# A change to a kernel

A Trainium2 kernel in Tile. Each change is traced through the code before it is run; then its result is given, and at the end why.

## The inputs

From the reference program:

~~~python
D_MODEL = 1024
BATCH = 1
SEQ = 2048
DEPTH = 2
GRID_W = 64
CTX_LEN = 256
HEAD_DIM = 64
BLOCK_Q = 128
ROPE_THETA = 10000.0
EPS = 1e-6
NEG_INF = -1e30
A_HEADS = 8
A_KV_HEADS = 2
B_HEADS = 8
NA_ROWS = 8
NA_COLS = 16
C_HEADS = 4
D_HEADS = 8
D_KV_HEADS = 2
D_WINDOW = 128
MIX_EVEN = (A_HEADS + B_HEADS) * HEAD_DIM
MIX_ODD = C_HEADS * 2 * HEAD_DIM + D_HEADS * HEAD_DIM
EVEN_SPLITS = (A_HEADS * HEAD_DIM, A_KV_HEADS * HEAD_DIM, A_KV_HEADS * HEAD_DIM,
               B_HEADS * HEAD_DIM, B_HEADS * HEAD_DIM, B_HEADS * HEAD_DIM, MIX_EVEN)
ODD_SPLITS = (C_HEADS * 2 * HEAD_DIM, C_HEADS * 2 * HEAD_DIM, C_HEADS * 2 * HEAD_DIM,
              D_HEADS * HEAD_DIM, D_KV_HEADS * HEAD_DIM, D_KV_HEADS * HEAD_DIM, MIX_ODD)
IN_EVEN = sum(EVEN_SPLITS)
IN_ODD = sum(ODD_SPLITS)
N_EVEN = (DEPTH + 1) // 2
N_ODD = DEPTH // 2
SCALE = HEAD_DIM ** -0.5
kernel_name = 'hybrid_prefix_dit_block'
_drawn_inputs = setup_inputs
def setup_inputs(seed: int = 0) -> dict:
    key = jax.random.key(seed)
    ks = jax.random.split(key, 17)
    f32 = jnp.float32
    def nrm(k, shape, s):
        return jax.random.normal(k, shape, f32) * s
    return {
        'x': nrm(ks[0], (BATCH, SEQ, D_MODEL), 1.0),
        'c': nrm(ks[1], (BATCH, D_MODEL), 1.0),
        'ctx': nrm(ks[2], (BATCH, CTX_LEN, D_MODEL), 1.0),
        'c_ctx': nrm(ks[3], (D_MODEL,), 1.0),
        'w_mod': nrm(ks[4], (DEPTH, D_MODEL, 3 * D_MODEL), 0.5 * D_MODEL ** -0.5),
        'b_mod': nrm(ks[5], (DEPTH, 3 * D_MODEL), 0.02),
        'w_in_even': nrm(ks[6], (N_EVEN, D_MODEL, IN_EVEN), D_MODEL ** -0.5),
        'w_out_even': nrm(ks[7], (N_EVEN, MIX_EVEN, D_MODEL), MIX_EVEN ** -0.5),
        'a_q_norm': 1.0 + nrm(ks[8], (N_EVEN, HEAD_DIM), 0.02),
        'a_k_norm': 1.0 + nrm(ks[9], (N_EVEN, HEAD_DIM), 0.02),
        'b_rpb': nrm(ks[10], (N_EVEN, B_HEADS, 2 * NA_ROWS - 1, 2 * NA_COLS - 1), 0.1),
        'w_in_odd': nrm(ks[11], (N_ODD, D_MODEL, IN_ODD), D_MODEL ** -0.5),
        'w_out_odd': nrm(ks[12], (N_ODD, MIX_ODD, D_MODEL), MIX_ODD ** -0.5),
        'c_lambda': nrm(ks[13], (N_ODD, 4, HEAD_DIM), 0.1),
        'c_subln': 1.0 + nrm(ks[14], (N_ODD, 2 * HEAD_DIM), 0.02),
        'd_sinks': nrm(ks[15], (N_ODD, D_HEADS), 0.5),
        'final_norm': 1.0 + nrm(ks[16], (D_MODEL,), 0.02),
    }
def setup_inputs(seed=0):
    import zlib
    import numpy as np
    out = dict(_drawn_inputs(seed))
    spreads = {}
    factors = {'ctx': 3.459,
     'b_mod': 4.96,
     'a_q_norm': 8.0,
     'a_k_norm': 8.0,
     'b_rpb': 42.059,
     'c_lambda': 8.0,
     'c_subln': 37.469,
     'd_sinks': 64.0,
     'final_norm': 8.107}
    for name, (base, spread) in spreads.items():
        noise = np.random.default_rng([zlib.crc32(name.encode()), seed]).standard_normal(out[name].shape)
        drawn = base * np.exp(spread * noise) if base else spread * noise
        out[name] = jnp.asarray(drawn.astype(out[name].dtype))
    for name, factor in factors.items():
        out[name] = (out[name] * factor).astype(out[name].dtype)
    return out
~~~

## The kernel

This version passes the check below. Parts that the changes do not touch are left out, as marked.

~~~python
import math
from contextlib import ExitStack
import concourse.bass as bass
import concourse.tile as tile
from concourse import mybir
from concourse.masks import make_identity
F32 = mybir.dt.float32
F16 = mybir.dt.float16
AF = mybir.ActivationFunctionType
ALU = mybir.AluOpType
AX = mybir.AxisListType
PSUM = bass.MemoryType.PSUM
DRAM = bass.MemoryType.DRAM
P = 128
DM = 1024
NLAT = 2048
NCTX = 256
NTOK = NLAT + NCTX
NT = NTOK // P
NPAIR = NT // 2
HD = 64
NIN = 3328
EPS = 1e-6
NEG = -1e30
LNP = math.log(16.0)
T15 = 2.0 ** 15
LAM0 = 0.8 - 0.6 * math.exp(-0.3)
class Build:
    rate0, rate1 = 0.69, 0.53
    lag = 3
    evac_act = True
    lvec = (4, 1)
    def __init__(self, ctx, nc, tc, I, out):
        self.ctx, self.nc, self.tc, self.I, self.out = ctx, nc, tc, I, out
        self.flip = 0
        self.consts()
    def pool(self, stack, name, bufs=1, space=None):
        kw = {} if space is None else {"space": space}
        return stack.enter_context(self.tc.tile_pool(name=name, bufs=bufs, **kw))
    def mm(self, out, l, r, s=True, e=True, skip=False):
        self.nc.tensor.matmul(out=out, lhsT=l, rhs=r, start=s, stop=e, skip_group_check=skip)
    def consts(self):
        nc, I = self.nc, self.I
        cp = self.cp = self.pool(self.ctx, "const")
        dp = self.dp = self.pool(self.ctx, "scratch", space=DRAM)
        self.idf = cp.tile([P, P], F32, name="idf")
        make_identity(nc, self.idf)
        self.idh = cp.tile([P, P], F16, name="idh")
        make_identity(nc, self.idh)
        self.ones = cp.tile([P, P], F32, name="ones")
        nc.vector.memset(self.ones, 1.0)
        self.mhalf = cp.tile([P, 32], F32, name="mhalf")
        nc.vector.memset(self.mhalf, -0.5)
        self.lnp = cp.tile([P, 1], F32, name="lnp")
        nc.vector.memset(self.lnp, LNP)
        self.mod = [cp.tile([P, 24, 2], F32, name=f"mod{l}") for l in range(2)]
        self.sc = [cp.tile([P, 2, 8], F32, name=f"sc{l}") for l in range(2)]
        self.sh = [cp.tile([P, 2, 8], F32, name=f"sh{l}") for l in range(2)]
        self.hn = [cp.tile([P, 1], F32, name=f"hn{l}") for l in range(2)]
        self.F = {}
        self.rope_c = cp.tile([P, 16, HD], F32, name="rope_c")
        self.rope_s = cp.tile([P, 16, HD], F32, name="rope_s")
        self.qk = [dp.tile([26 if l else 26, P, NTOK], F16, name=f"qk{l}") for l in range(2)]
        self.v64 = [dp.tile([10 if l == 0 else 2, P, NT, 129], F16, name=f"v64_{l}") for l in range(2)]
        self.vC = dp.tile([4, P, NT, 257], F16, name="vC")
        self.G = [dp.tile([NTOK, DM], F32, name=f"G{l}") for l in range(2)]
        self.y = [dp.tile([NTOK, DM], F32, name=f"y{l}") for l in range(2)]
        self.x1 = dp.tile([NTOK, DM], F32, name="x1")
    def small(self, name, w=1):
        return self.smp.tile([P, w], F32, name=name, tag=f"s{w}_{name}")
    def powm(self, out, in_, w):
        self.nc.gpsimd.tensor_tensor(out=out, in0=in_, in1=self.mhalf[:, :w], op=ALU.pow)
    def cvecs(self, sp):
        nc, I = self.nc, self.I
        cc = sp.tile([16, P], F32, name="cc")
        nc.sync.dma_start(out=cc[0:8], in_=I["c"].rearrange("o (k p) -> (o k) p", p=P))
        nc.sync.dma_start(out=cc[8:16], in_=I["c_ctx"].rearrange("(k p) -> k p", p=P))
        th = sp.tile([16, P], F32, name="cc_th")
        nc.scalar.activation(out=th, in_=cc, func=AF.Tanh, scale=0.5)
        nc.vector.tensor_scalar(out=cc, in0=cc, scalar1=0.5, scalar2=None, op0=ALU.mult)
        nc.vector.scalar_tensor_tensor(out=th, in0=th, scalar=1.0, in1=cc, op0=ALU.add, op1=ALU.mult)
        ps = self.ptr.tile([P, 512], F32, name="ptr")
        nc.tensor.transpose(out=ps[:, 0:16], in_=th, identity=self.idf[:16, :16])
        self.cT = self.cp.tile([P, 2, 8], F32, name="cT")
        nc.vector.tensor_copy(out=self.cT.rearrange("p a b -> p (a b)"), in_=ps[:, 0:16])
        bm = sp.tile([48, P], F32, name="bm")
        nc.sync.dma_start(out=bm, in_=I["b_mod"].rearrange("l (k p) -> (l k) p", p=P))
        ps2 = self.ptr.tile([P, 512], F32, name="ptr")
        nc.tensor.transpose(out=ps2[:, 0:48], in_=bm, identity=self.idf[:48, :48])
        self.bT = self.cp.tile([P, 48], F32, name="bT")
        nc.vector.tensor_copy(out=self.bT, in_=ps2[:, 0:48])
    def mod_cols(self, l, j, wp):
        nc = self.nc
        wt = wp.tile([P, 8, 256], F32, name="wmod")
        nc.sync.dma_start(out=wt, in_=self.I["w_mod"][l, :, j * 256:(j + 1) * 256].rearrange("(k p) j -> p k j", p=P))
        ps = self.ptr.tile([P, 512], F32, name="ptr")
        for g in range(2):
            for k in range(8):
                self.mm(ps[:, 2 * g:2 * g + 2], wt[:, k, g * P:(g + 1) * P], self.cT[:, :, k], k == 0, k == 7)
        for g in range(2):
            cc = 2 * j + g
            nc.vector.tensor_scalar(out=self.mod[l][:, cc, :], in0=ps[:, 2 * g:2 * g + 2],
                                    scalar1=self.bT[:, 24 * l + cc:24 * l + cc + 1], scalar2=None, op0=ALU.add)
    def mod_scales(self, l):
        nc = self.nc
        sc1 = self.small("sc1", 16)
        nc.vector.tensor_scalar(out=sc1.rearrange("p (a k) -> p k a", a=2), in0=self.mod[l][:, 8:16, :],
                                scalar1=1.0, scalar2=None, op0=ALU.add)
        sq = self.small("sq32", 32)
        nc.vector.scalar_tensor_tensor(out=sq[:, 0:16], in0=sc1, scalar=2048.0, in1=sc1, op0=ALU.mult, op1=ALU.mult)
# ... lines 111 to 121 left out
    def norm_from_sum(self, part, norm, rnorm):
        nc = self.nc
        ps = self.ptr.tile([P, 512], F32, name="ptr")
        self.mm(ps[:, 0:1], self.ones, part)
        n2 = self.small("n2")
        nc.vector.tensor_scalar(out=n2, in0=ps[:, 0:1], scalar1=1e-24, scalar2=None, op0=ALU.max)
        self.powm(rnorm, n2, 1)
        nc.vector.tensor_tensor(out=norm, in0=n2, in1=rnorm, op=ALU.mult)
    def rows(self, src, p, t):
        return src[(2 * p + t) * P:(2 * p + t + 1) * P, :]
    def src_rows(self, l, p, t):
        if l:
            return self.rows(self.x1, p, t)
        if p < NPAIR - 1:
            return self.I["x"][0, (2 * p + t) * P:(2 * p + t + 1) * P, :]
        return self.I["ctx"][0, t * P:(t + 1) * P, :]
    def hT_load(self, l, p):
# ... lines 139 to 141 left out
        for t in range(2):
            xt = self.xp.tile([P, DM], F32, name="xt", bufs=4)
            nc.sync.dma_start(out=xt, in_=self.src_rows(l, p, t))
            junk = self.xp.tile([P, DM], F16, name="xjunk", bufs=1)
# ... lines 146 to 154 left out
    def hT_make(self, l, p, xn, hp):
        nc = self.nc
        hT = hp.tile([P, 8, 2, 256], F16, name=f"hT{p}")
        a = 1 if p == NPAIR - 1 else 0
        for kk in range(4):
            ps = self.pmm.tile([P, 512], F32, name="pmm")
# ... lines 161 to 165 left out
            tf = self.xp.tile([P, 2, 256], F32, name="hf32")
# ... lines 167 to 175 left out
    def split_w(self, key, src, ncol, wp, tag):
        nc = self.nc
        st = self.wst.tile([P, 8, ncol], F32, name="wst")
        nc.sync.dma_start(out=st, in_=src.rearrange("(k p) j -> p k j", p=P))
        tiles = [wp.tile([P, 2, ncol], F16, name=f"{tag}", tag=tag) for _ in range(8)]
# ... lines 181 to 185 left out
        norm = self.cp.tile([P, 1], F32, name=f"F_{key}")
# ... lines 187 to 196 left out
    def project(self, hT, W):
        ps = self.pmm.tile([P, 512], F32, name="pmm")
        for t in range(2):
            o = ps[:, t * 256:(t + 1) * 256]
            sl = slice(t * P, (t + 1) * P)
            for k in range(8):
                self.mm(o, hT[:, k, 0, sl], W[k][:, 0], k == 0, False)
                self.mm(o, hT[:, k, 0, sl], W[k][:, 1], False, False)
                self.mm(o, hT[:, k, 1, sl], W[k][:, 0], False, k == 7)
                if k % 2:
                    yield ps
    def to_qk(self, l, p, nh, unit0, HL):
        self.deferred.append((l, p, nh, unit0, HL))
    def run_deferred(self):
        for d in self.deferred:
            self.qk_out(*d)
        self.deferred = []
    def qk_out(self, l, p, nh, unit0, HL):
        nc = self.nc
        ps = self.ptr.tile([P, 512], F32, name="ptr").bitcast(F16)
# ... lines 217 to 220 left out
        st = self.tp.tile([P, 4, 256], F16, name="qkst")
# ... lines 222 to 228 left out
    def rope(self, src, p, nh, eng_cos, eng_sin):
        nc = self.nc
        C = self.rope_c[:, 2 * p:2 * p + 2].unsqueeze(2).broadcast_to([P, 2, nh, HD])
        t1 = self.tp.tile([P, 2, 4, HD], F32, name="rp1", tag="rp1")
        t2 = self.tp.tile([P, 2, 4, HD], F32, name="rp2", tag="rp2")
# ... lines 234 to 243 left out
    def post_qk(self, l, p, ps, nh, unit0, rope):
# ... lines 245 to 248 left out
        HL = self.tp.tile([P, 2, 4, 2, HD], F16, name="HL")
# ... lines 250 to 257 left out
    def post_qkA(self, p, ps, nh, unit0, gain, key):
        nc = self.nc
        src = ps[:, :].rearrange("p (t x) -> p t x", t=2)[:, :, :nh * HD].rearrange("p t (h d) -> p t h d", d=HD)
        sq = self.tp.tile([P, 2, 4, HD], F32, name="rp2", tag="rp2")
# ... lines 262 to 269 left out
        xg = self.tp.tile([P, 2, 4, HD], F32, name="xg")
# ... lines 271 to 277 left out
        HL = self.tp.tile([P, 2, 4, 2, HD], F16, name="HL")
# ... lines 279 to 281 left out
    def epsA(self, key):
        if not hasattr(self, "_epsA"):
            self._epsA = {}
        if key not in self._epsA:
            nc = self.nc
            e = self.cp.tile([P, 1], F32, name=f"eps_{key}")
# ... lines 288 to 294 left out
    def post_v(self, dst, p, ps, c0, nh, d, h0):
        nc = self.nc
        w = 2 * d + 1
        st = self.vst[w][self.vi % 3]
        self.vi += 1
        src = ps[:, :].rearrange("p (t x) -> p t x", t=2)[:, :, c0:c0 + nh * d].rearrange("p t (h d) -> p h t d", d=d)
        nc.scalar.activation(out=st[:, :nh, :, d:2 * d], in_=src, func=AF.Copy, scale=1.0 / T15)
        for t in range(2):
            nc.vector.scalar_tensor_tensor(out=st[:, :nh, t, 0:d], in0=src[:, :, t], scalar=1.0 / T15,
                                           in1=st[:, :nh, t, d:2 * d], op0=ALU.mult, op1=ALU.subtract)
        nc.sync.dma_start(out=dst[h0:h0 + nh, :, 2 * p:2 * p + 2, :].rearrange("h r t x -> r h t x"), in_=st[:, :nh])
    def post_z(self, l, p, ps, c0, zs, gs):
        nc = self.nc
        th = self.tp.tile([P, 512], F32, name="zth", tag="rp1")
        nc.scalar.activation(out=th, in_=ps, func=AF.Tanh, scale=zs)
        zz = self.tp.tile([P, 512], F32, name="zz", tag="rp2")
        nc.vector.tensor_scalar(out=zz, in0=ps, scalar1=gs, scalar2=None, op0=ALU.mult)
        nc.vector.scalar_tensor_tensor(out=zz, in0=th, scalar=1.0, in1=zz, op0=ALU.add, op1=ALU.mult)
        nc.sync.dma_start(out=self.G[l][p * 256:(p + 1) * 256, c0:c0 + 256].rearrange("(t q) x -> q t x", t=2),
                          in_=zz.rearrange("q (t x) -> q t x", t=2))
    def col(self, name):
        return self.cp.tile([P, 1], F32, name=name)
    def hf(self, l, key, c, name, extra=None):
        nc = self.nc
        t = self.col(name)
        nc.vector.tensor_scalar(out=t, in0=self.F[key], scalar1=self.hn[l], scalar2=c, op0=ALU.mult, op1=ALU.mult)
        if extra is not None:
            nc.vector.tensor_tensor(out=t, in0=t, in1=extra, op=ALU.mult)
        return t
    def t_block(self, Q, qs, segs, parts, W, vs, esc, out, sink=None):
        nc = self.nc
        S = self.pS.tile([P, 1024], F32, name="pS")
        for kh, kl, c, n in segs:
            self.mm(S[:, c:c + n], Q[:, qs], kh, True, False)
            self.mm(S[:, c:c + n], Q[0:64, qs], kl, False, True)
        Sb = self.ap.tile([P, 832], F32, name="Sb")
        ms = self.small("ms", 2)
# ... lines 332 to 346 left out
        Pm = self.ap.tile([P, 832], F32, name="Pm")
        nc.scalar.activation(out=Pm[:, :W], in_=Sb[:, :W], func=AF.Exp, scale=esc[0], bias=nb)
        H = self.ap.tile([P, 832], F16, name="Ph")
        L = self.ap.tile([P, 832], F16, name="Pl")
# ... lines 351 to 355 left out
        PT = self.pT.tile([P, 2, 512], F32, name="pT").bitcast(F16)
        TT = self.ap.tile([P, 2, 896], F16, name="PTs")
# ... lines 358 to 366 left out
        O = self.pO.tile([P, 512], F32, name="pO")
# ... lines 368 to 377 left out
        a = self.ap.tile([P, HD], F32, name="oa")
        nc.scalar.activation(out=a, in_=O[:, 0:64], func=AF.Copy, scale=r)
        nc.vector.scalar_tensor_tensor(out=out, in0=O[:, 64:128], scalar=r, in1=a, op0=ALU.mult, op1=ALU.add)
    def load_k(self, l, unit, pool, rows=64):
        nc = self.nc
        KH = pool.tile([P, NTOK], F16, name="KH")
        KL = pool.tile([65, NTOK], F16, name="KL")
        nc.sync.dma_start(out=KH[0:64], in_=self.qk[l][unit, 0:64])
        nc.sync.dma_start(out=KH[64:128], in_=self.qk[l][unit, 0:64])
        nc.sync.dma_start(out=KL[0:64], in_=self.qk[l][unit, 64:128])
        if rows == 65:
            nc.gpsimd.memset(KL[64:65], T15)
        return KH, KL
    def load_q(self, l, unit, pool):
        Q = pool.tile([P, NTOK], F16, name="Q")
        n = NTOK if l == 0 else NLAT
        self.nc.sync.dma_start(out=Q[:, :n], in_=self.qk[l][unit, :, :n])
        return Q
    def load_v(self, src, h, pool, w=129):
        V = pool.tile([P, NT, w], F16, name="V")
        self.nc.sync.dma_start(out=V, in_=src[h])
        return V
    def segs(self, KH, KL, k0, c0, n):
        r, c = [], c0
        while c < c0 + n:
            w = min(c0 + n, (c // 512 + 1) * 512) - c
            k = k0 + c - c0
            r.append((KH[:, k:k + w], KL[0:64, k:k + w], c, w))
            c += w
        return r
    def b_bias(self, h, esc8):
        nc = self.nc
        raw = self.bp.tile([P, 14, 64], F32, name="braw")
# ... lines 411 to 414 left out
        UE, UI = self.UE, self.UI
# ... lines 416 to 423 left out
    def b_tables(self):
        nc = self.nc
        self.UE = self.bp.tile([P, 22, 64], F32, name="bue")
        self.UI = self.bp.tile([P, 13, 64], F32, name="bui")
        nc.gpsimd.memset(self.UE[:, 0:4], 0.0)
        nc.gpsimd.memset(self.UE[:, 18:22], 0.0)
        nc.gpsimd.memset(self.UI[:, 0:4], 0.0)
    def b_head(self, h, esc, esc8):
        nc = self.nc
        KH, KL = self.load_k(0, 18 + h, self.kp)
        Q = self.load_q(0, 10 + h, self.kp)
        V = self.load_v(self.v64[0], 2 + h, self.kp)
        UE, UI = self.b_bias(h, esc8)
        yb = self.yp.tile([P, NT, HD], F32, name="yb")
        cv = [(V[:, 16], P), (V[:, 17], P)]
        for i in range(18):
# ... lines 440 to 442 left out
            elif 2 <= i <= 13:
                W = 832
# ... lines 445 to 447 left out
            else:
                t0 = 0 if i < 2 else 12
                W = 768
# ... lines 451 to 463 left out
    def a_ctx(self, esc):
        nc = self.nc
        for g in range(2):
            KH, KL = self.load_k(0, 8 + g, self.kp)
            V = self.load_v(self.v64[0], g, self.kp)
            for h in range(4 * g, 4 * g + 4):
                Q = self.load_q(0, h, self.kp)
                yb = self.yp.tile([P, NT, HD], F32, name="yb")
# ... lines 472 to 477 left out
    def d_head(self, g, hq, KV, esc):
        nc = self.nc
        KH, KL, V = KV
        h = 4 * g + hq
        Q = self.load_q(1, 16 + h, self.kp)
        yb = self.yp.tile([P, NT, HD], F32, name="yb")
        sink = self.sinks[:, h:h + 1]
        for i in range(16):
# ... lines 486 to 496 left out
            W = win + 256
# ... lines 498 to 501 left out
    def pipeline(self, blocks):
        prev = None
        for blk, after in blocks:
# ... lines 505 to 508 left out
                    after()
                continue
            next(blk)
            yield True
            if prev is not None:
                yield from self.finish_block(prev)
            prev = (blk, [])
        if prev is not None:
            yield from self.finish_block(prev)
    def finish_block(self, prev):
        next(prev[0])
        yield True
        for _ in prev[0]:
            pass
        for f in prev[1]:
            f()
        yield True
    def r_front(self, l, unit, qb, KH):
        nc = self.nc
        Qt = self.qp.tile([P, 256], F16, name="Qt")
        Q2 = self.qp.tile([65, 256], F16, name="Q2")
        nc.sync.dma_start(out=Qt, in_=self.qk[l][unit, :, qb * 256:(qb + 1) * 256])
        nc.sync.dma_start(out=Q2[0:64], in_=self.qk[l][unit, 0:64, qb * 256:(qb + 1) * 256])
        self.Qcur = (Qt, Q2)
        yield
        Zs = []
        for t in range(2):
            mx = self.small("mx", 5)
            for j in range(5):
                c, n = j * 512, min(512, NTOK - j * 512)
                ps = self.pM.tile([P, 512], F32, name="pM")
                self.mm(ps[:, :n], Qt[:, t * P:(t + 1) * P], KH[:, c:c + n])
                nc.vector.tensor_reduce(out=mx[:, j:j + 1], in_=ps[:, :n], op=ALU.max, axis=AX.X)
                yield
            m = self.small("m")
            nc.vector.tensor_reduce(out=m, in_=mx, op=ALU.max, axis=AX.X)
            Z = self.Z[self.zi % 4]
            self.zi += 1
            nc.vector.tensor_scalar(out=Z[:, 64:65], in0=m, scalar1=-1.0 / T15, scalar2=None, op0=ALU.mult)
            Zs.append(Z)
        yield
        pz = self.pM.tile([P, 512], F32, name="pM")
        for t in range(2):
            self.mm(pz[0:65, t * P:(t + 1) * P], Zs[t], self.idh)
        nc.scalar.copy(out=Q2[64:65], in_=pz[64:65, 0:256])
    def r_scores(self, g, Q, KH, KL, esc):
        nc = self.nc
        Qt, Q2 = Q
        kts = list(range(4 * g, min(4 * g + 4, NT)))
        n = len(kts) * 256
        S = self.pS.tile([P, 1024], F32, name="pS")
        for j, kt in enumerate(kts):
            o = S[:, j * 256:(j + 1) * 256]
            self.mm(o, KH[:, kt * P:(kt + 1) * P], Qt, True, False)
            self.mm(o, KL[:, kt * P:(kt + 1) * P], Q2, False, True)
        Pm = self.wp.tile([P, 1024], F32, name="Pm", bufs=3)
        nc.scalar.activation(out=Pm[:, :n], in_=S[:, :n], func=AF.Exp, scale=esc[0], bias=self.lnp)
        H = self.wp.tile([P, 1024], F16, name="H", bufs=self.lag + 2)
        L = self.wp.tile([P, 1024], F16, name="L", bufs=self.lag + 2)
        nc.scalar.copy(out=H[:, :n], in_=Pm[:, :n])
        eng = nc.vector if g in self.lvec else nc.gpsimd
        eng.tensor_tensor(out=L[:, :n], in0=Pm[:, :n], in1=H[:, :n], op=ALU.subtract)
        return kts, H, L
    def r_values(self, kts, H, L, Ov, V, d):
        for j, kt in enumerate(kts):
            for t in range(2):
                sl = slice(j * 256 + t * P, j * 256 + (t + 1) * P)
                first = kt == 0 and t == 0
                last = kt == NT - 1 and t == 1
                if d == 64:
                    self.mm(Ov[:, t, 0:129], H[:, sl], V[:, kt, :], first, False, True)
                    self.mm(Ov[:, t, 64:129], L[:, sl], V[:, kt, 64:129], False, last, True)
                else:
                    self.mm(Ov[:, t, 0:129], H[:, sl], V[:, kt, 128:257], first, False, True)
                    self.mm(Ov[:, t, 0:128], H[:, sl], V[:, kt, 0:128], False, False, True)
                    self.mm(Ov[:, t, 0:129], L[:, sl], V[:, kt, 128:257], False, last, True)
    def r_phase(self, units, front, back, finish, d, fillers):
        pend, Qs = [], []
        for u in units[:2]:
            for _ in front(u):
                pass
            Qs.append(self.Qcur)
        credit = [0.0] * len(fillers)
        def values():
            u, g, args, V = pend.pop(0)
            if g == 0:
                o = self.pO.tile([P, 512], F32, name="pO")
                self.Ov = o[:, 0:258].rearrange("p (t x) -> p t x", t=2)
            self.r_values(*args, self.Ov, V, d)
            if g == 4:
                finish(u, self.Ov)
        for n, u in enumerate(units):
            Q = Qs.pop(0)
            f = iter(())
            if n + 2 < len(units):
                f = front(units[n + 2])
                next(f)
                Qs.append(self.Qcur)
            KH, KL, V, esc = back(u)
            for g in range(5):
                args = self.r_scores(g, Q, KH, KL, esc)
                for _ in range((3, 3, 2, 2, 3)[g]):
                    next(f, None)
                for i, (filler, rate) in enumerate(fillers):
                    credit[i] += rate
                    while credit[i] >= 1.0:
                        credit[i] -= 1.0
                        filler.step()
                if len(pend) == self.lag:
                    values()
                pend.append((u, g, args, V))
        while pend:
            values()
    def out_pair(self, l, p, y2, W, gate):
        nc = self.nc
        for t in range(2):
            yg = y2[t]
            am = self.small("am")
            nc.vector.tensor_reduce(out=am, in_=yg, op=ALU.max, axis=AX.X, apply_absolute_value=True)
            nc.vector.tensor_scalar(out=am, in0=am, scalar1=1e-30, scalar2=None, op0=ALU.max)
            ar = self.small("ar")
            nc.vector.reciprocal(out=ar, in_=am)
            nc.vector.tensor_scalar(out=yg, in0=yg, scalar1=ar, scalar2=2.0 ** 14, op0=ALU.mult, op1=ALU.mult)
            yield
            yT = self.op.tile([P, 2, 8, P], F16, name="yT")
            for hf in range(2):
                ps = self.pX.tile([P, 512], F32, name="pX")
                for k in range(4):
                    kk = hf * 4 + k
                    nc.tensor.transpose(out=ps[:, k * P:(k + 1) * P], in_=yg[:, kk * P:(kk + 1) * P], identity=self.idf)
                pv = ps[:, :].rearrange("p (k x) -> p k x", x=P)
                nc.scalar.copy(out=yT[:, 0, hf * 4:hf * 4 + 4], in_=pv)
                nc.vector.tensor_tensor(out=yT[:, 1, hf * 4:hf * 4 + 4], in0=pv, in1=yT[:, 0, hf * 4:hf * 4 + 4],
                                        op=ALU.subtract)
                yield
            xo = self.op.tile([P, DM], F32, name="xo")
            nc.sync.dma_start(out=xo, in_=self.src_rows(l, p, t))
            for hf in range(2):
                cs = slice(hf * 512, (hf + 1) * 512)
                ps = self.pX.tile([P, 512], F32, name="pX")
                for k in range(8):
                    self.mm(ps, yT[:, 0, k], W[k][:, 0, cs], k == 0, False)
                    self.mm(ps, yT[:, 0, k], W[k][:, 1, cs], False, False)
                    self.mm(ps, yT[:, 1, k], W[k][:, 0, cs], False, k == 7)
                    if k < 7:
                        yield
                tt = self.op.tile([P, 512], F32, name="ot")
                nc.vector.scalar_tensor_tensor(out=tt, in0=ps, scalar=am, in1=gate()[:, cs], op0=ALU.mult, op1=ALU.mult)
                nc.gpsimd.tensor_tensor(out=xo[:, cs], in0=xo[:, cs], in1=tt, op=ALU.add)
                yield
            if l == 0:
                nc.sync.dma_start(out=self.rows(self.x1, p, t), in_=xo)
            else:
                self.final(p, t, xo)
    def final(self, p, t, xo):
        nc = self.nc
        junk = self.op.tile([P, DM], F16, name="fj", bufs=1)
        ss = self.small("fss")
        nc.scalar.activation(out=junk, in_=xo, func=AF.Square, accum_out=ss)
        nc.vector.tensor_scalar(out=ss, in0=ss, scalar1=1.0 / DM, scalar2=EPS, op0=ALU.mult, op1=ALU.add)
        rs = self.small("frs")
        self.powm(rs, ss, 1)
        nc.vector.scalar_tensor_tensor(out=xo, in0=xo, scalar=rs, in1=self.fn, op0=ALU.mult, op1=ALU.mult)
        nc.sync.dma_start(out=self.out[0, (2 * p + t) * P:(2 * p + t + 1) * P, :], in_=xo)
    def bcast(self, src, n, name, pool):
        t = pool.tile([P, n], F32, name=name)
        self.nc.sync.dma_start(out=t, in_=bass.AP(tensor=src.tensor, offset=src.offset, ap=[[0, P], [1, n]]))
        return t
    def layer_front(self, l, stack):
        nc, I = self.nc, self.I
        w_in = I["w_in_even" if l == 0 else "w_in_odd"][0]
        hp = self.pool(stack, f"hT{l}")
        self.tp = self.pool(stack, f"t{l}", 2)
        self.wst = self.pool(stack, f"wst{l}", 1)
        wp = self.pool(stack, f"w{l}", 16)
        if l == 0:
            chunks = [("qb0", 768), ("kb0", 1280), ("vb0", 1792), ("qb1", 1024), ("kb1", 1536), ("vb1", 2048),
                      ("qa0", 0), ("qa1", 256), ("kva", 512), ("z0", 2304), ("z1", 2560), ("z2", 2816), ("z3", 3072)]
        else:
            chunks = [("kvd", 2048), ("qd0", 1536), ("qd1", 1792), ("qc0", 0), ("qc1", 256), ("kc0", 512), ("kc1", 768),
                      ("vc0", 1024), ("vc1", 1280), ("z0", 2304), ("z1", 2560), ("z2", 2816), ("z3", 3072)]
        xs = ExitStack()
        self.xp = self.pool(xs, f"x{l}", 2)
        if l == 0:
            sp = self.pool(xs, "mods", 1)
            mp = self.pool(xs, "modw", 5)
            self.cvecs(sp)
        xns = {0: self.hT_load(l, 0)}
        W = self.split_w(f"{l}{chunks[0][0]}", w_in[:, chunks[0][1]:chunks[0][1] + 256], 256, wp, "wk")
        if l == 0:
            for j in range(8):
                self.mod_cols(l, j, mp)
# ... lines 701 to 705 left out
        for ci, (name, c0) in enumerate(chunks):
# ... lines 707 to 720 left out
            for p in range(npair):
# ... lines 722 to 745 left out
                elif kind == "qd":
                    self.post_qk(1, p, ps, 4, 16 + 4 * int(name[2]), True)
                elif name == "kvd":
                    self.post_qk(1, p, ps, 2, 24, True)
                    self.post_v(self.v64[1], p, ps, 128, 2, 64, 0)
                elif kind == "qc":
                    self.post_qk(1, p, ps, 4, 4 * int(name[2]), True)
                elif kind == "kc":
                    self.post_qk(1, p, ps, 4, 8 + 4 * int(name[2]), True)
                elif kind == "vc":
                    self.post_v(self.vC, p, ps, 0, 2, 128, 2 * int(name[2]))
# ... lines 757 to 759 left out
            W = Wn
# ... lines 761 to 763 left out
    def front_pools(self, l, s):
        self.pmm = self.pool(s, f"pmm{l}", 2, PSUM)
        self.ptr = self.pool(s, f"ptr{l}", 1, PSUM)
        self.pS = self.pool(s, f"pS{l}", 1, PSUM)
        self.pT = self.pool(s, f"pT{l}", 1, PSUM)
# ... lines 769 to 772 left out
        for w, nh in ((129, 4),) if l == 0 else ((129, 2), (257, 2)):
            self.vst[w] = [vp.tile([P, nh, 2, w], F16, name=f"vst{w}_{i}") for i in range(3)]
            for v in self.vst[w]:
                self.nc.gpsimd.memset(v[:, :, :, w - 1:w], 1.0)
    def attn_pools(self, l, s):
        self.kp = self.pool(s, f"kv{l}")
        self.ap = self.pool(s, f"at{l}", 2)
        self.yp = self.pool(s, f"ya{l}", 2)
    def esc(self, name, l, kq, kk):
        nc = self.nc
        e = self.hf(l, kq, 0.125 * 2.0 ** -30, f"esc_{name}", self.F[kk])
        nc.vector.tensor_tensor(out=e, in0=e, in1=self.hn[l], op=ALU.mult)
        n = self.col(f"nesc_{name}")
        nc.vector.tensor_scalar(out=n, in0=e, scalar1=-1.0, scalar2=None, op0=ALU.mult)
        return e, n
    def interleave(self, front, attn, done, start, rate):
        acc = 0.0
        for st in front:
            if st == "q":
                if start in done:
                    acc += rate
                    while acc >= 1.0:
                        if next(attn, False) is not True:
                            acc = 0.0
                            break
# ... lines 798 to 802 left out
    def dense_kv(self, l, unit, vsrc, h, pool, w, tag):
        nc = self.nc
        KH = pool.tile([P, NTOK], F16, name=f"KH{tag}")
        KL = pool.tile([65, NTOK], F16, name=f"KL{tag}")
# ... lines 807 to 812 left out
        V = pool.tile([P, NT, w], F16, name=f"V{tag}")
        nc.sync.dma_start(out=V, in_=vsrc[h])
        return KH, KL, V
    def layer0(self):
        nc, I = self.nc, self.I
        with ExitStack() as s:
            self.front_pools(0, s)
            gm = []
            for nm in ("a_q_norm", "a_k_norm"):
                g = self.bcast(I[nm], HD, f"g_{nm}", self.cp)
                m = self.col(f"gm_{nm}")
                nc.vector.tensor_reduce(out=m, in_=g, op=ALU.max, axis=AX.X, apply_absolute_value=True)
                nc.vector.tensor_scalar(out=m, in0=m, scalar1=1e-12, scalar2=None, op0=ALU.max)
                r = self.small("gr")
# ... lines 827 to 837 left out
            def blocks():
                for half in range(2):
                    e = self.esc(f"b{half}", 0, f"0qb{half}", f"0kb{half}")
                    e8 = self.col(f"e8_{half}")
                    nc.vector.reciprocal(out=e8, in_=e[0])
                    for h in range(4 * half, 4 * half + 4):
                        yield from self.b_head(h, e, e8)
                assert "kva" in done
                yield from self.a_ctx(self.escA)
            def attn():
                self.attn_pools(0, s)
                self.bp = self.pool(s, "bias")
                self.mask_e = self.bp.tile([P, 64], F32, name="mask_e")
                nc.sync.dma_start(out=self.mask_e, in_=I["mask_e"])
                rp = self.bp.tile([120, 127], F32, name="rp")
                nc.vector.memset(rp, 0.0)
                nc.sync.dma_start(out=rp[:, 48:79], in_=I["b_rpb"].rearrange("o h r c -> (o h r) c"))
                self.rpad = self.dp.tile([120, 64, 127], F32, name="rpad")
                nc.sync.dma_start(out=self.rpad, in_=rp.unsqueeze(1).broadcast_to([120, 64, 127]))
                self.b_tables()
                yield True
                yield from self.pipeline(blocks())
            self.interleave(self.layer_front(0, s), attn(), done, "vb0", self.rate0)
        if self.upto == 1:
            return
        with ExitStack() as s:
            self.smp = self.pool(s, "smA", 6)
            kv = self.pool(s, "kvA")
            wo = self.pool(s, "woA")
            self.back_pools("A", s)
            K = [self.dense_kv(0, 8 + g, self.v64[0], g, kv, 129, g) for g in range(2)]
            filler, bg = Filler(), Filler()
            gates = [None, None]
            def prep():
                with ExitStack() as s2:
                    self.wst = self.pool(s2, "wstA")
                    yield from self.out_weights(0, wo, True)
                for a in range(2):
                    gates[a] = yield from self.gate_row(0, a, self.F["wo0"], wo, f"gate0{a}")
                bg.add(mods())
            def mods():
                with ExitStack() as s2:
                    mp = self.pool(s2, "modA", 2)
                    yield from self.mod_vector(1, mp)
                self.mod_scales(1)
            filler.add(prep())
            cur = {}
            def front(u):
                return self.r_front(0, u[1], u[0], K[u[1] // 4][0])
            def back(u):
                qb, h = u
                if h == 0:
                    ya = [self.yp.tile([P, DM], F32, name=f"ya{t}") for t in range(2)]
                    cur[qb] = ya
                    for t in range(2):
                        nc.sync.dma_start(out=ya[t][:, 512:1024], in_=self.rows(self.y[0], qb, t)[:, 512:1024])
                return K[h // 4] + (self.escA,)
            def finish(u, O):
                qb, h = u
                ya = cur[qb]
                r = self.small("r", 2)
                nc.vector.reciprocal(out=r, in_=O[:, :, 128])
                a = self.wp.tile([P, 2, HD], F32, name="oa", bufs=2)
                for t in range(2):
                    nc.scalar.activation(out=a[:, t], in_=O[:, t, 0:64], func=AF.Copy, scale=r[:, t:t + 1])
                    nc.vector.scalar_tensor_tensor(out=ya[t][:, h * HD:(h + 1) * HD], in0=O[:, t, 64:128],
                                                   scalar=r[:, t:t + 1], in1=a[:, t], op0=ALU.mult, op1=ALU.add)
                if h == 7:
                    self.gated(0, qb, ya)
                    filler.add(self.out_pair(0, qb, ya, self.W, lambda: gates[0]))
            self.r_phase([(qb, h) for qb in range(8) for h in range(8)], front, back, finish, 64, ((filler, 1.1), (bg, 0.25)))
            bg.drain()
            yc = [self.yp.tile([P, DM], F32, name=f"ya{t}") for t in range(2)]
            for t in range(2):
                nc.sync.dma_start(out=yc[t], in_=self.rows(self.y[0], 8, t))
            self.gated(0, 8, yc)
            filler.add(self.out_pair(0, 8, yc, self.W, lambda: gates[1]))
            filler.drain()
    def gated(self, l, p, ya):
        nc = self.nc
        for t in range(2):
            gl = self.gp.tile([P, DM], F32, name="gl")
            nc.sync.dma_start(out=gl, in_=self.rows(self.G[l], p, t))
            nc.gpsimd.tensor_tensor(out=ya[t], in0=ya[t], in1=gl, op=ALU.mult)
    def mod_vector(self, l, mp):
        nc = self.nc
        for j in range(12):
            wt = mp.tile([P, 8, 256], F32, name="wmod")
            nc.sync.dma_start(out=wt, in_=self.I["w_mod"][l, :, j * 256:(j + 1) * 256].rearrange("(k p) j -> p k j", p=P))
            for a in range(2 if j < 8 else 1):
                acc = mp.tile([P, 256], F32, name="macc")
                for k in range(8):
                    c = self.cT[:, a, k:k + 1]
                    if k == 0:
                        nc.vector.tensor_scalar(out=acc, in0=wt[:, k], scalar1=c, scalar2=None, op0=ALU.mult)
                    else:
                        nc.vector.scalar_tensor_tensor(out=acc, in0=wt[:, k], scalar=c, in1=acc, op0=ALU.mult, op1=ALU.add)
                    if k == 3:
                        yield
                yield
                ps = self.pX.tile([P, 512], F32, name="pX")
                for g in range(2):
                    self.mm(ps[:, g:g + 1], acc[:, g * P:(g + 1) * P], self.ones[:, 0:1])
                nc.vector.tensor_tensor(out=self.mod[l][:, 2 * j:2 * j + 2, a], in0=ps[:, 0:2],
                                        in1=self.bT[:, 24 * l + 2 * j:24 * l + 2 * j + 2], op=ALU.add)
                yield
    def out_weights(self, l, wo, keep):
        nc = self.nc
        src = self.I["w_out_even" if l == 0 else "w_out_odd"][0]
        ssw = self.small("ssw", 8)
        W = [wo.tile([P, 2, DM], F16, name=f"wo{k}") for k in range(8)]
        def load(k):
            t = self.wst.tile([P, DM], F32, name=f"wst{k}" if keep else "wst")
            nc.sync.dma_start(out=t, in_=src[k * P:(k + 1) * P])
            return t
        st = [load(k) for k in range(8)] if keep else None
        for k in range(8):
            t = st[k] if keep else load(k)
            nc.vector.tensor_tensor_reduce(out=W[k][:, 0], in0=t, in1=t, scale=1.0, scalar=0.0, op0=ALU.mult,
                                           op1=ALU.add, accum_out=ssw[:, k:k + 1])
            yield
        s1 = self.small("ssw1")
        nc.vector.tensor_reduce(out=s1, in_=ssw, op=ALU.add, axis=AX.X)
        norm = self.col(f"F_wo{l}")
        rs = self.small("wrs")
        self.ptr = self._As(self.pX, "pX")
        self.norm_from_sum(s1, norm, rs)
        sw = self.col(f"wsc_wo{l}")
        nc.vector.tensor_scalar(out=sw, in0=rs, scalar1=T15, scalar2=None, op0=ALU.mult)
        yield
        for k in range(8):
            t = st[k] if keep else load(k)
            nc.scalar.activation(out=W[k][:, 0], in_=t, func=AF.Copy, scale=sw)
            nc.vector.scalar_tensor_tensor(out=W[k][:, 1], in0=t, scalar=sw, in1=W[k][:, 0],
                                           op0=ALU.mult, op1=ALU.subtract)
            yield
        self.F[f"wo{l}"] = norm
        self.W = W
    def gate_row(self, l, which, wnorm, pool, name):
        nc = self.nc
        g = pool.tile([P, DM], F32, name=name)
        for hf in range(2):
            ps = self.pX.tile([P, 512], F32, name="pX")
            for k in range(4):
                c = self.mod[l][:, 16 + hf * 4 + k, which:which + 1]
                self.mm(ps[:, k * P:(k + 1) * P], c.broadcast_to([P, P]), self.idf)
            nc.vector.tensor_scalar(out=g[:, hf * 512:(hf + 1) * 512], in0=ps, scalar1=wnorm, scalar2=2.0 ** -29,
                                    op0=ALU.mult, op1=ALU.mult)
            yield
        return g
    class _As:
        def __init__(self, pool, name):
            self.pool, self.name = pool, name
        def tile(self, shape, dt, name=None, **kw):
            return self.pool.tile(shape, dt, name=self.name, **kw)
    def back_pools(self, tag, s):
        nc = self.nc
        self.pM = self.pool(s, f"pM{tag}", 2, PSUM)
        self.pX = self.pool(s, f"pX{tag}", 1, PSUM)
        self.pS = self.pool(s, f"pS{tag}", 2, PSUM)
        self.pO = self.pool(s, f"pO{tag}", 1, PSUM)
        self.qp = self.pool(s, f"q{tag}", 4)
        self.wp = self.pool(s, f"wk{tag}", 3)
        self.yp = self.pool(s, f"y{tag}", 1)
        self.gp = self.pool(s, f"g{tag}", 2)
        self.op = self.pool(s, f"o{tag}", 2)
        zp = self.pool(s, f"z{tag}")
        self.Z = [zp.tile([P, 65], F16, name=f"Z{i}") for i in range(4)]
        for z in self.Z:
            nc.gpsimd.memset(z, 0.0)
        self.zi = 0
    def layer1(self):
        nc, I = self.nc, self.I
        with ExitStack() as s:
            self.front_pools(1, s)
            done = set()
            def blocks():
                for g in range(2):
                    assert f"qd{g}" in done
                    e = self.esc(f"d{g}", 1, f"1qd{g}", "1kvd")
                    KH, KL = self.load_k(1, 24 + g, self.kp)
                    V = self.load_v(self.v64[1], g, self.kp)
                    for hq in range(4):
                        yield from self.d_head(g, hq, (KH, KL, V), e)
            def attn():
                self.attn_pools(1, s)
                bp = self.pool(s, "maskd")
                self.mask_d = bp.tile([P, 896], F32, name="mask_d")
                nc.sync.dma_start(out=self.mask_d, in_=I["mask_d"])
                self.sinks = self.bcast(I["d_sinks"], 8, "sinks", bp)
                yield True
                yield from self.pipeline(blocks())
            self.interleave(self.layer_front(1, s), attn(), done, "qd0", self.rate1)
        if self.upto == 3:
            return
        with ExitStack() as s:
            self.smp = self.pool(s, "smC", 6)
            self.back_pools("C", s)
            kv = self.pool(s, "kvC", 2)
            wo = self.pool(s, "woC")
            lv = self.bcast(I["c_lambda"], 256, "lv", self.cp)
            lp = self.small("lp", 2)
            pr = self.cp.tile([P, 2, 64], F32, name="lpr")
            lv4 = lv.rearrange("p (a b d) -> p a b d", a=2, b=2)
            nc.vector.tensor_tensor(out=pr, in0=lv4[:, :, 0], in1=lv4[:, :, 1], op=ALU.mult)
            nc.vector.tensor_reduce(out=lp, in_=pr, op=ALU.add, axis=AX.X)
            le = self.small("le", 2)
            nc.scalar.activation(out=le, in_=lp, func=AF.Exp)
            lam = self.col("lam")
            nc.vector.tensor_tensor(out=lam, in0=le[:, 1:2], in1=le[:, 0:1], op=ALU.subtract)
            nc.vector.tensor_scalar(out=lam, in0=lam, scalar1=-LAM0, scalar2=None, op0=ALU.add)
            sub = self.bcast(I["c_subln"], 128, "subln", self.cp)
            nc.vector.tensor_scalar(out=sub, in0=sub, scalar1=1.0 - LAM0, scalar2=None, op0=ALU.mult)
            isv = [self.hf(1, f"1vc{i}", 2.0 ** -15, f"isv{i}") for i in range(2)]
            lsv = []
            for i in range(2):
                t = self.col(f"lsv{i}")
                nc.vector.tensor_tensor(out=t, in0=isv[i], in1=lam, op=ALU.mult)
                lsv.append(t)
            escs = [self.esc(f"c{i}", 1, f"1qc{i}", f"1kc{i}") for i in range(2)]
            K = {}
            def kvs(h):
                if h not in K:
                    K[h] = [self.dense_kv(1, 8 + 2 * h + m, None, 0, kv, 0, m) for m in range(2)]
                    V = kv.tile([P, NT, 257], F16, name="V")
                    nc.sync.dma_start(out=V, in_=self.vC[h])
                    K[h].append(V)
                return K[h]
            filler = Filler()
            gate = [None]
            def prep():
                self.fn = self.bcast(I["final_norm"], DM, "fn", wo)
                with ExitStack() as s2:
                    self.wst = self.pool(s2, "wstC", 3)
                    yield from self.out_weights(1, wo, False)
                gate[0] = yield from self.gate_row(1, 0, self.F["wo1"], wo, "gate1")
            filler.add(prep())
            o0s = {}
            def front(u):
                h, qb, m = u
                return self.r_front(1, 2 * h + m, qb, kvs(h)[m][0])
            def back(u):
                h, qb, m = u
                ks = kvs(h)
                return ks[m] + (ks[2], escs[h // 2])
            def finish(u, O):
                h, qb, m = u
                r = self.small("r", 2)
                nc.vector.reciprocal(out=r, in_=O[:, :, 128])
                nc.vector.tensor_scalar(out=r, in0=r, scalar1=(lsv if m else isv)[h // 2], scalar2=None, op0=ALU.mult)
                if m == 0:
                    o0 = self.wp.tile([P, 2, P], F32, name="o0")
                    for t in range(2):
                        nc.vector.tensor_scalar(out=o0[:, t], in0=O[:, t, 0:128], scalar1=r[:, t:t + 1], scalar2=None,
                                                op0=ALU.mult)
                    o0s[0] = o0
                    return
                o0 = o0s[0]
                yc = self.wp.tile([P, 2, P], F32, name="yc")
                ss = self.small("css", 2)
                jk = self.wp.tile([P, P], F16, name="cj")
                for t in range(2):
                    nc.vector.scalar_tensor_tensor(out=yc[:, t], in0=O[:, t, 0:128], scalar=r[:, t:t + 1],
                                                   in1=o0[:, t], op0=ALU.mult, op1=ALU.add)
                    nc.scalar.activation(out=jk, in_=yc[:, t], func=AF.Square, accum_out=ss[:, t:t + 1])
                nc.vector.tensor_scalar(out=ss, in0=ss, scalar1=1.0 / P, scalar2=EPS, op0=ALU.mult, op1=ALU.add)
                rs = self.small("crs", 2)
                self.powm(rs, ss, 2)
                for t in range(2):
                    nc.vector.scalar_tensor_tensor(out=yc[:, t], in0=yc[:, t], scalar=rs[:, t:t + 1], in1=sub,
                                                   op0=ALU.mult, op1=ALU.mult)
                nc.sync.dma_start(out=self.y[1][qb * 256:(qb + 1) * 256, h * P:(h + 1) * P]
                                  .rearrange("(t q) d -> q t d", t=2), in_=yc)
                if h == 3:
                    ys = [self.yp.tile([P, DM], F32, name=f"ya{t}") for t in range(2)]
                    for t in range(2):
                        nc.sync.dma_start(out=ys[t], in_=self.rows(self.y[1], qb, t))
                    self.gated(1, qb, ys)
                    filler.add(self.out_pair(1, qb, ys, self.W, lambda: gate[0]))
# ... lines 1117 to 1120 left out
    def __init__(self):
        self.q = []
    def add(self, g):
        self.q.append(g)
    def step(self):
        while self.q:
            try:
                next(self.q[0])
                return
            except StopIteration:
                self.q.pop(0)
    def drain(self):
        while self.q:
            self.step()
def dit_block(nc, tc, I, out, upto=9, dbg=None):
    with ExitStack() as ctx:
        b = Build(ctx, nc, tc, I, out)
        b.upto = upto
        b.layer0()
        if upto > 2:
            b.layer1()
        if dbg:
            dbg(b)
_INS = ["x", "c", "ctx", "c_ctx", "w_mod", "b_mod", "w_in_even", "w_out_even", "a_q_norm", "a_k_norm", "b_rpb",
# ... lines 1145 to 1165 left out
def kernel(**inputs):
# ... lines 1167 to 1172 left out
    I = {n: nc.dram_tensor(n, a.shape, mybir.dt.from_np(a.dtype), kind="ExternalInput").ap() for n, a in arrays.items()}
    out = nc.dram_tensor("out", (1, NLAT, DM), F32, kind="ExternalOutput").ap()
    with tile.TileContext(nc, schedule_with_timeline_sim=True) as tc:
        dit_block(nc, tc, I, out)
    r = run_bass_kernel_spmd(nc, [arrays], core_ids=[0])
    return r.results[0]["out"]
~~~

## The check

Each version is built for the chip and then run in the instruction-level simulator with its race detector on. The run must end, and the outputs must be finite and agree with the reference within bounds. A version can fail by a data race, a semaphore race, a deadlock, NaN or inf, wrong values, a read of memory that it has not written, or a refusal by the build. The simulator fills memory that was never written with NaN and refuses most reads of bytes that still belong to an earlier tile. Tile gives a tile its slot at its first write; tiles of one tag take their slots in the order in which the code first writes them, while other ready work may be reordered; a deadlock over slots is found when the kernel is built. The race detector takes semaphore waits and drains, with what follows from them, as order. Queue order serves between TensorE's matmuls and transposes, except in the row-tile case below; on another engine it does not order a compute instruction's write after an earlier compute instruction's read, whatever the distance. It also counts as data races, when nothing orders them, two engines on one PSUM bank and 32-partition quadrant, reads included; two matmuls from different row tiles of one tiling mode into one bank and quadrant; and two Pool instructions in which different Q7 cores both read or both write the same 16 partitions, the cores being counted from each operand's start partition. A wait on an engine's compute instruction covers its earlier compute instructions. Most reads of SBUF or PSUM bytes last written under another tensor's name are refused, padding included.

## Change 1, to the kernel above

~~~diff
--- before.py
+++ after.py
@@ -28,8 +28,9 @@
 class Build:
     rate0, rate1 = 0.69, 0.53
     lag = 3
+    manual = True
     evac_act = True
-    lvec = (4, 1)
+    lvec = (4,)
     def __init__(self, ctx, nc, tc, I, out):
         self.ctx, self.nc, self.tc, self.I, self.out = ctx, nc, tc, I, out
         self.flip = 0
@@ -584,6 +585,7 @@
                     self.mm(Ov[:, t, 0:129], L[:, sl], V[:, kt, 128:257], False, last, True)
     def r_phase(self, units, front, back, finish, d, fillers):
         pend, Qs = [], []
+        stack = ExitStack()
         for u in units[:2]:
             for _ in front(u):
                 pass
@@ -597,6 +599,8 @@
             self.r_values(*args, self.Ov, V, d)
             if g == 4:
                 finish(u, self.Ov)
+        if self.manual:
+            stack.enter_context(self.tc.manual_schedule(engines={mybir.EngineType.PE}))
         for n, u in enumerate(units):
             Q = Qs.pop(0)
             f = iter(())
@@ -619,6 +623,7 @@
                 pend.append((u, g, args, V))
         while pend:
             values()
+        stack.close()
     def out_pair(self, l, p, y2, W, gate):
         nc = self.nc
         for t in range(2):
@@ -935,7 +940,7 @@
                     if k == 3:
                         yield
                 yield
-                ps = self.pX.tile([P, 512], F32, name="pX")
+                ps = self.pM.tile([P, 512], F32, name="pM")
                 for g in range(2):
                     self.mm(ps[:, g:g + 1], acc[:, g * P:(g + 1) * P], self.ones[:, 0:1])
                 nc.vector.tensor_tensor(out=self.mod[l][:, 2 * j:2 * j + 2, a], in0=ps[:, 0:2],
@@ -960,7 +965,7 @@
         nc.vector.tensor_reduce(out=s1, in_=ssw, op=ALU.add, axis=AX.X)
         norm = self.col(f"F_wo{l}")
         rs = self.small("wrs")
-        self.ptr = self._As(self.pX, "pX")
+        self.ptr = self._As(self.pM, "pM")
         self.norm_from_sum(s1, norm, rs)
         sw = self.col(f"wsc_wo{l}")
         nc.vector.tensor_scalar(out=sw, in0=rs, scalar1=T15, scalar2=None, op0=ALU.mult)
@@ -998,7 +1003,7 @@
         self.pO = self.pool(s, f"pO{tag}", 1, PSUM)
         self.qp = self.pool(s, f"q{tag}", 4)
         self.wp = self.pool(s, f"wk{tag}", 3)
-        self.yp = self.pool(s, f"y{tag}", 1)
+        self.yp = self.pool(s, f"y{tag}", 2 if tag == "A" else 1)
         self.gp = self.pool(s, f"g{tag}", 2)
         self.op = self.pool(s, f"o{tag}", 2)
         zp = self.pool(s, f"z{tag}")
~~~

### Trace

1. The diff, in order.
 - Class attributes: `manual = True` is new, and `lvec` goes from `(4, 1)` to `(4,)`. The L subtraction of group 1 moves from VectorE to GpSimd (tags Pm, H, L).
 - `r_phase`: an ExitStack is created; after the first two fronts it enters `manual_schedule` for PE, and it is closed after the last `values()`.
 - `mod_vector`: its PSUM tile moves from pool pX (1 slot) to pM (2 slots).
 - `out_weights`: `self.ptr` now aliases pM, so `norm_from_sum` writes a pM tile.
 - `back_pools`: yp gets 2 slots per tag for "A" and stays at 1 for "C". Tags ya0 and ya1 are affected.

2. The moved subtraction. `eng.tensor_tensor(out=L[:, :n], in0=Pm[:, :n], in1=H[:, :n], op=ALU.subtract)` has only SBUF operands: Pm in F32, H and L in F16. The Trainium skill's PSUM page bars GpSimd from PSUM, and none is involved here. Groups 0, 2 and 3 already take this form on GpSimd. All operands start at partition 0, so core k handles partitions 16k..16k+15 in this and in the neighbouring full-height Pool instructions. H comes from ScalarE and L goes to TensorE, both across engines with waits. Values are unchanged: the difference of the same two inputs, rounded to F16.

3. What the PE context means. With the PE stream held to code order, a matmul that waits for a slot blocks every later matmul. The question at each PSUM or SBUF slot is whether its release needs a PE instruction that comes later in the code. `manual_schedule` itself is not defined on the page; its existence is not judged.

4. PSUM count: pM 2 banks, pX 1, pS 2 tiles of 1024 fp32 = 4 banks, pO 1. The sum is 8, unchanged.

5. Does any pX holder span a yield while another user asks for pX? `out_pair` holds `ps` through `if k < 7: yield`, seven yields with the group open. The bg generator `mods()` runs between those yields. On pX its matmul would sit in PE order before the rest of the open group, which is the cycle in question. After the diff it takes pM. The remaining pX users are `out_pair` and `gate_row`, both run from the one `filler` queue, whose `step` advances only `self.q[0]`. Two pX tiles are therefore never open in interleaved order.

6. Does any pM holder span a yield? `r_front`: matmul, then `tensor_reduce`, then yield. The `pz` tile: two matmuls and the copy, no yield inside. `mod_vector`: two matmuls and the `tensor_tensor`, then yield. `norm_from_sum`: matmul, `tensor_scalar`, `powm`, multiply, no yield. Every pM tile has its readers in the code before the next pM tile starts. Tile k+2 waits for readers of an earlier pM tile, whose inputs are all earlier in code. In `mod_vector` two one-column groups share the bank, but each is one start-and-stop matmul; the second start clears bits, not data, so column 0 survives.

7. pO has one slot. `values()` at g = 0 allocates it; the previous tile was read by `finish` at g = 4, earlier in code. But `finish` in layer 0 writes `ya[t][:, h*HD:...]`, so pO's release depends on a ya slot. This is the main suspicion.

8. ya in A, run by hand. One qb is 8 units × 5 groups = 40 groups; filler credit is 1.1 per group, so 44 steps per qb. `prep`: 8 + 1 + 8 yields in `out_weights`, plus 2 gate rows × 2 = 21, finished before group 20. Unit (0,7) has its g = 4 at group 39, and `values()` runs it 3 groups later, at 42; `out_pair(0)` is added there. Its yields per t are 1 + 2 + 2×(7+1) = 19, so 38 in all, about 35 groups: done near 77. Its last transposes of ya1 fall at about step 22, near group 62. ya of qb = 1 is first written at `back` of unit 8 (group 40) into the second slot; with a single slot it would have waited for transposes lying later in PE order. ya of qb = 2 comes at group 80, after group 62: slot free by earlier PE instructions. Middle trip: `out_pair(3)` is added near 162, and its transposes end near 182, before group 200, where qb = 5 needs the slot. 38 is below 44, so no backlog builds. At the end `yc` is written after the context closes, when the transposes of `out_pair(6)` are long past.

9. ya in C stays at one slot. There `finish` at h == 3 loads `ys` and only `gated` and `out_pair(qb)` read it; no pO reader touches it. A late `ys` delays only `out_pair(qb)`, which stands in the filler queue behind `out_pair(qb-1)`, the releaser. The gl tiles wait in the same direction. The SP, Pool and DVE streams are not in the manual set, so a waiting ys load does not pin Qt loads behind it. The unit list and rates of C are left out; this argument does not use them.

10. Other slots. H and L have lag + 2 = 5. At most three pending groups plus the current one are live when the new one is written: 4. S has 2 slots, freed by the Exp before later scores. Qt has 4, with units n, n+1, n+2 live: 3. Front: the opening `next` plus 13 later ones; 12 yields need 12 more to finish, so Q2 row 64 is written before its unit's scores. Z cycles over 4, two per front; each reader matmul is earlier in code.

11. bg: `mods()` opens modA after wstA closes; `macc` is built by DVE from wmod, with releases by earlier DVE or PE work. 60 yields at 0.25 per group fit into 80 steps of 320 groups. `bg.drain()` follows anyway.

12. Space in A, growth 2 × 4096 = 8 KiB. kv 27720, wo with gates 40960, q 4096, wk 33792, y 16384, g 8192, o 20480, z under 1 KiB, wstA 32768 (modA, 18432, comes later): about 185,400 bytes. Printed const tiles are near 14.4 KiB and small tiles near 3 KiB, giving about 203,400 against about 212,900. Constants in omitted lines, mostly one-column tiles, would have to exceed about 9 KiB.

13. Weighing. No new operand is illegal, and no wait disappears: Tile still derives dependencies. The riskiest change is the fixed PE order against pO and ya; it is closed by `2 if tag == "A" else 1` together with 38 steps against 44. The pX hazard is closed by `ps = self.pM.tile(...)` in `mod_vector`. The remaining risk is a slot cycle in lines not printed. The forecast is a pass.

Verdict before the run: it passes the check (chance of passing: 83 in 100).

### Result

The version passed the check.

## Why change 1 passed

A near version deadlocked:

~~~text
DeadlockException: Deadlock detected!
Tile ya1_19300 (needed by I-19302, InstDMACopy from kernel.py::898) is waiting for a slot of tag 'ya1' (without tag= or offset=, a tile's tag is its name) of pool 'yA' (bufs=1); all of that tag's slots are held by ya1_17645.
Tile xo_21394 (needed by I-21395, InstDMACopy from kernel.py::650) is waiting for a slot of tag 'xo' (without tag= or offset=, a tile's tag is its name) of pool 'oA' (bufs=2); all of that tag's slots are held by xo_19603, xo_20364.
[cut]
~~~

From that version to this one:

~~~diff
--- before.py
+++ after.py
@@ -941,5 +941,5 @@
                         yield
                 yield
-                ps = self.pX.tile([P, 512], F32, name="pX")
+                ps = self.pM.tile([P, 512], F32, name="pM")
                 for g in range(2):
                     self.mm(ps[:, g:g + 1], acc[:, g * P:(g + 1) * P], self.ones[:, 0:1])
@@ -966,5 +966,5 @@
         norm = self.col(f"F_wo{l}")
         rs = self.small("wrs")
-        self.ptr = self._As(self.pX, "pX")
+        self.ptr = self._As(self.pM, "pM")
         self.norm_from_sum(s1, norm, rs)
         sw = self.col(f"wsc_wo{l}")
@@ -1004,5 +1004,5 @@
         self.qp = self.pool(s, f"q{tag}", 4)
         self.wp = self.pool(s, f"wk{tag}", 3)
-        self.yp = self.pool(s, f"y{tag}", 1)
+        self.yp = self.pool(s, f"y{tag}", 2 if tag == "A" else 1)
         self.gp = self.pool(s, f"g{tag}", 2)
         self.op = self.pool(s, f"o{tag}", 2)
~~~

The context `manual_schedule(engines={mybir.EngineType.PE})` evidently holds TensorE to code order; this is read from the code and the near version's message. A matmul may then never wait for a slot that only a later matmul frees.

The tightest place is ya. `back` for qb = 1 loads it at group 40. `finish` of unit (1,0), at group 47, must read O and write both ya tiles before the single pO slot is free for the values at group 48. The transposes that release qb = 0's ya1 come near group 62. With one slot, the PE would stand at group 48 for ever. The near message fits: ya1 waits for a slot "held by ya1_17645", in pool 'yA' with bufs=1. No ya0 line is printed, and its transposes fall before group 47. The printed xo waiter is likely downstream of the stalled output matmuls.

`2 if tag == "A" else 1` removes that cycle: qb = 2 needs its slot at group 80, after group 62.

The `mod_vector` move to pM removes a second likely cycle (not run alone): its pX matmul could fall inside an `out_pair` group held open over seven yields.

On a chip. No chip run of this version is shown, and a pass in the simulator leaves that open.

The trace in hindsight. Steps 7 and 8 decided it: pO's release depends on a ya slot, and 38 `out_pair` steps against 44 per qb keep two slots enough. Recounted, 42 for the first `out_pair`, about 62 for the last ya1 transposes, 80 for the next need, and 60 `mod_vector` yields all hold.



Step 3 took `manual_schedule` to hold TensorE to code order and left its existence unjudged, and step 12 guessed that constants in omitted lines stay under about 9 KiB; step 9 had no unit list or rates for C. The pass settles that the build accepts the context, that the space fits and that C builds without a slot cycle. The near message confirms the ya wait of step 8; the pX cycle of step 5 is not named in its printed part.

To carry over. When a change pins the TensorE stream to code order, check for each PSUM or SBUF slot a matmul waits on, directly or through an evacuation's output tile, that its release needs no matmul later in that order. Count the interleaved generators' steps to place both.
